# Two-layer modulated transformer trunk with attention, convolution and gated feed-forward

A Trainium2 kernel in Tile, and a series of changes to it. Each change is traced through the code, then its result is given.

The kernel runs two layers over 512 latent and 256 context tokens, with features on the 128 partitions and tokens along the free dimension. Each fp32 operand of `group_steps` is split into a `hi` and a `lo` F32R tile, and `group_steps` adds three products in PSUM to recover precision. A start phase follows the `START` list to build modulation, the first norm and the first key/value tiles `kv0`; each layer then runs GQA, neighbourhood attention, a gated convolution, a merge and a feed-forward in the chunks of `HID_CHUNKS`. Tiles share slots by tag, such as 31 of tag `u`, six of `U`, and PSUM tags `mm`, `s`, `t`, `o` with 3, 2, 2 and 1. Semaphore waits come from the tracked reads and writes of each tile, the DRAM tiles `crow`, `xd`, `gd` and `od` included.

## The inputs

The reference program's inputs, by name, type and shape:

~~~text
x: float32 [1, 512, 1024]
c: float32 [1, 1024]
ctx: float32 [1, 256, 1024]
c_ctx: float32 [1024]
w_mod: float32 [2, 1024, 6144]
b_mod: float32 [2, 6144]
norm1_g: float32 [2, 1024]
norm2_g: float32 [2, 1024]
w_in: float32 [2, 1024, 6400]
conv_w: float32 [2, 31, 512]
conv_b: float32 [2, 512]
conv_ln_g: float32 [2, 512]
conv_ln_b: float32 [2, 512]
w_conv_out: float32 [2, 512, 1024]
na_rpb: float32 [2, 8, 15, 31]
w_na_out: float32 [2, 512, 1024]
q_norm_g: float32 [2, 64]
k_norm_g: float32 [2, 64]
w_gqa_out: float32 [2, 512, 1024]
w_out: float32 [2, 1024, 1024]
w_ffn_in: float32 [2, 1024, 5632]
w_ffn_out: float32 [2, 2816, 1024]
final_g: float32 [1024]
~~~

## The kernel

This version passes the check below. Parts that the changes do not touch are left out, as marked.

~~~python
from contextlib import ExitStack
import concourse.bass as bass
import concourse.tile as tile
from concourse import mybir
from concourse._compat import with_exitstack
from concourse.masks import make_identity
F32 = mybir.dt.float32
F32R = mybir.dt.float32r
AF = mybir.ActivationFunctionType
ALU = mybir.AluOpType
AX = mybir.AxisListType
PSUM = bass.MemoryType.PSUM
DRAM = bass.MemoryType.DRAM
PE = mybir.EngineType.PE
SP = mybir.EngineType.SP
P = 128
DEPTH = 2
D = 1024
KT = D // P
SEQ = 512
CTX = 256
TOK = SEQ + CTX
EPS = 1e-6
NEG = -1e30
NPRE = 3
NB = 4
SKEW = 3
NHID = 22
HID_CHUNKS = ((0, 8), (8, 7), (15, 7))
TAPS = 31
PAD = 15
START = (
    "x0 lA0 x1 x2 q0 tA0 lA1 q1 k0 x3 a1 q2 x4 a2 tA1 lA2 q3 x5 a3 q4 x6 a4 tA2 lA3 q5 x7 a5 q6 a6 lB0 "
    "tA3 q7 lB1 fA a7 lB2 hB0 r0 hB1 eB0 lB3 FA r1 v0 eB1 r2 tB0 hB3 lC0 GA tB1 eB3 W0 lC1 tB2 r3 hC0 lC2 "
    "tB3 U0 hC1 lC3 r4 eC0 fB lD0 hC2 FB eC1 lD1 r5 tC0 eC2 tC1 hD0 v1 d0 tC2 ED0 hD1 lD2 GB tC3 d1 n0 "
    "lD3 W1 N0 tD0 fC N1 H0 FC eD1 n1 hD2 g0 m0 H1 d2 tD1 hD3 eD2 j0 n2 g1 m1 H2 eD3 tD2 j1 d3 k1 tD3 m2 "
    "n3 g2 fD N3 d4 H3 FD GC j2 GD m3 n4 g3 d5 H4 U1 j3 n5 H5 m4 g4 d6 M5 j4 d7 n6 g5 H6 j5 n7 m6 g6 H7 "
    "m7 j6 g7 j7")
SPLIT = "B0 B1 B3 C0 C1 C2 D0 D1 D2 D3".split()
MOD_DVE = (0, 1, 3)
BEFORE = ('k0 g0 v0 b3 b2 b5 q0 g1 b3 g2 s0 v1 s1 b5 v2 b3 s2 g3 q1 b15 v3 s3',
          'g0 v0 k0 g1 v1 b2 q0 g2 s0 b5 b3 v2 b6 s1 g3 s2 v3 q1 s3 b15')
GATES_GQA = ((8, 9, 24), (2, 10, 22))
GATES_NA = ((2, 7, 2, 2), (6, 5, 7, 6))
SHARES = ((0.45, 0.45, 0.95, 1.05), (0.35, 0.55, 0.75, 1.0))
UNITS_AHEAD = (1.5, 3)
UNITS_LEFT = (3, 3)
PACE = ((0.91, 1.15), (0.89, 1.3))
SEG0_AT = ((7, 15), (10, 16), (5, 9), (5, 12))
SEG0_EVERY = (2, 2, 2, 2)
SEG1_AT = ((3, 5), (1, 4), (5, 16))
JOIN_AT = (2, None, 2)
LOW_PART = (('pdpppdpp', 'pdddppdp'), ('dppppppp', 'pppddppd'), ('dppppppd', 'dppddpdp'))
MOD_SPLIT = 8
MOD_STEPS = 17
V_N1, V_N2, V_CB, V_LG, V_LB, V_CW, V_BM = 0, 8, 16, 20, 24, 28, 152
V_LAYER = 200
V_FINAL = DEPTH * V_LAYER
NVEC = V_FINAL + 8
def f32(ap):
    return ap.bitcast(F32)
@with_exitstack
def trunk(es: ExitStack, tc: tile.TileContext, xin, cvec, vecs, gq, rope, wmod_s, wmod_t, w_in, w_gqa,
          rpb, w_br, w_out, w_fi, w_fo, out):
    nc = tc.nc
    act, dve, pool, pe, dma = nc.scalar, nc.vector, nc.gpsimd, nc.tensor, nc.sync
    cp = es.enter_context(tc.tile_pool(name="const", bufs=1))
    mp = es.enter_context(tc.tile_pool(name="main", bufs=1))
    dp = es.enter_context(tc.tile_pool(name="spill", bufs=1, space=DRAM))
    pp = es.enter_context(tc.tile_pool(name="psum", bufs=1, space=PSUM))
    def unit(name, dt=F32):
        return mp.tile([P, TOK], dt, tag="u", bufs=31, name=name)
    def wide(name, dt=F32):
        return mp.tile([P, 816], dt, tag="U", bufs=6, name=name)
    def small(name, n):
        return mp.tile([P, n], F32, tag="sm%d" % n, bufs=8, name=name)
    PS_BUFS = dict(mm=3, s=2, t=2, o=1)
    def psum(tag, name):
        return pp.tile([P, 512], F32, tag=tag, bufs=PS_BUFS[tag], name=name)
    turn = [0]
    def psum_any(name):
        turn[0] += 1
        return psum(("mm", "s", "mm", "s", "s")[turn[0] % 5], name)
    ident = cp.tile([P, P], F32, name="ident")
    make_identity(nc, ident)
    ones = cp.tile([P, P], F32, name="ones")
    dve.memset(ones, 1.0)
    mhalf = cp.tile([P, 24], F32, name="mhalf")
    dve.memset(mhalf, -0.5)
    cT = cp.tile([P, KT, 2], F32, name="cT")
    dma.dma_start(cT, cvec)
    vec = cp.tile([P, NVEC], F32, name="vec")
    dma.dma_start(vec, vecs)
    cs = cp.tile([P, KT, 2], F32, name="cs")
    cth = cp.tile([P, KT, 2], F32, name="cth")
# ... lines 96 to 98 left out
    cs4 = cp.tile([P, KT, 4], F32R, name="cs4")
    dve.tensor_copy(cs4[:, :, 0:2], cs)
    dve.tensor_sub(cs4[:, :, 2:4], cs, f32(cs4[:, :, 0:2]))
    cs0 = cp.tile([P, KT, 4], F32, name="cs0")
    dve.memset(cs0, 0.0)
    dve.tensor_copy(cs0[:, :, 0:2], cs)
    sel = cp.tile([4, 2], F32, name="sel")
    dve.tensor_add(sel, ident[0:4, 0:2], ident[0:4, 2:4])
    mods = [cp.tile([P, 48, 2], F32, name="mods%d" % l) for l in range(DEPTH)]
    scl1 = [cp.tile([P, KT, 2], F32, name="scl1_%d" % l) for l in range(DEPTH)]
    scl2 = [cp.tile([P, KT, 2], F32, name="scl2_%d" % l) for l in range(DEPTH)]
    cb = cp.tile([P, 2, D], F32, name="cb")
    crow = dp.tile([KT, 2, P], F32, name="crow")
    hlb = cp.tile([P, DEPTH * 4], F32, name="hlb")
# ... lines 113 to 115 left out
    xd = dp.tile([KT, P, TOK], F32, name="xd")
    gd = [dp.tile([24, P, TOK], F32, name="gd%d" % l) for l in range(DEPTH)]
    od = [dp.tile([8, P, TOK], F32, name="od%d" % l) for l in range(DEPTH)]
    def lv(l, off, n=1):
        b = l * V_LAYER + off
        return vec[:, b:b + n]
    last_lo = [None]
    def raw_w(src, n):
        raw = mp.tile([P, 1024], F32, tag="wraw", bufs=2, name="wraw")
        dma.dma_start(raw[:, :n], src)
        return raw
    def split_w(raw, n):
        hi = mp.tile([P, 1024], F32R, tag="whi", bufs=3, name="whi")
        lo = mp.tile([P, 1024], F32R, tag="wlo", bufs=3, name="wlo")
        act.copy(hi[:, :n], raw[:, :n])
        last_lo[0] = dve.tensor_sub(lo[:, :n], raw[:, :n], f32(hi[:, :n])).ins
        return hi, lo
    def load_w(src, n):
        return split_w(raw_w(src, n), n)
    def load_wk(src, k):
        hi, lo = load_w(src, k * P)
        return (hi[:, :k * P].rearrange("p (k f) -> p k f", k=k),
                lo[:, :k * P].rearrange("p (k f) -> p k f", k=k))
    def group_steps(ps, wk, ah, al, c0, c1):
        n = len(ah)
        i = 0
        for k in range(n):
            for w, a in ((wk[0], ah), (wk[0], al), (wk[1], ah)):
                pe.matmul(ps[:, :c1 - c0], w[:, k, :], a[k][:, c0:c1], start=i == 0, stop=i == 3 * n - 1)
                i += 1
            yield 3 * (c1 - c0)
    def drain(steps):
        for _ in steps:
            pass
    def group(*args):
        drain(group_steps(*args))
    def mods_rest(l, blk, nv=2):
        st = {}
        f0 = blk * 4
        def piece(i, v):
            if i == 0 and v == 0:
                st["s"] = small("ms", 8)
            if v == 0:
                raw = st["raw"] = mp.tile([P, D], F32, tag="mraw", bufs=2, name="mraw")
                dma.dma_start(raw, wmod_t[l, f0 + i])
            raw = st["raw"]
            o = raw if v == nv - 1 else mp.tile([P, D], F32, tag="mprod", bufs=1, name="mprod")
            c = v * 4 + i
            dve.scalar_tensor_tensor(o, raw, 1.0, cb[:, v, :], ALU.mult, ALU.mult, accum_out=st["s"][:, c:c + 1])
        def fin():
            dve.tensor_tensor(mods[l][:, f0:f0 + 4, 0:nv],
                              st["s"].rearrange("p (v i) -> p i v", v=2)[:, :, 0:nv],
                              lv(l, V_BM + f0, 4).unsqueeze(2).broadcast_to([P, 4, nv]), ALU.add)
        return [lambda i=i, v=v: piece(i, v) for i in range(4) for v in range(nv)] + [fin]
    def make_scale(dst, l, goff, m0, nv=2):
        for v in range(nv):
            dve.scalar_tensor_tensor(dst[:, :, v], mods[l][:, m0:m0 + 8, v], 1.0, lv(l, goff, 8),
                                     ALU.add, ALU.mult)
    def col_power(acc, offs, scale, name):
        n = len(offs)
        ps = psum("t", "ss")
        for j, o in enumerate(offs):
            pe.matmul(ps[:, j:j + 1], acc[:, o:o + P], ones[:, 0:1], start=True, stop=True)
        return power(ps, n, scale, name)
    def power(ps, n, scale, name):
        v = small(name + "v", 24)
        dve.tensor_scalar(v[:, :n], ps[:, :n], scale, EPS, ALU.mult, ALU.add)
        r = small(name + "r", 24)
        pool.tensor_tensor(r[:, :n], v[:, :n], mhalf[:, :n], ALU.pow)
        return r
    def bcast_diag(r, n):
        dg = unit("dg")
        dve.tensor_tensor(dg[:, :n * P].rearrange("p (n t) -> p n t", t=P),
                          ident.unsqueeze(1).broadcast_to([P, n, P]),
                          r[:, :n].unsqueeze(2).broadcast_to([P, n, P]), ALU.mult)
        return dg
    def bcast_mm(dg, n, tag, name):
        res = []
        for c0 in range(0, n * P, 512):
            c1 = min(c0 + 512, n * P)
            ps = psum(tag, name)
            pe.matmul(ps[:, :c1 - c0], ones, dg[:, c0:c1], start=True, stop=True)
            res.append((ps, c0, c1))
        return res
    def bcast_cols(r, n, tag, name):
        return bcast_mm(bcast_diag(r, n), n, tag, name)
    def square_acc(xt, acc, f, c0, c1):
        if f == 0:
            act.activation(acc[:, c0:c1], xt[:, c0:c1], AF.Square)
        else:
            sq = unit("sq")
            act.activation(sq[:, c0:c1], xt[:, c0:c1], AF.Square)
            dve.tensor_add(acc[:, c0:c1], acc[:, c0:c1], sq[:, c0:c1])
    def seg_sums(acc, c0, c1):
        return col_power(acc, [c0 + j * P for j in range((c1 - c0) // P)], 1.0 / D, "n")
    def norm_seg(xts, r, seg, l, scl, m0, H, pat):
        c0, c1, v = seg
        ps = bcast_cols(r, (c1 - c0) // P, "s", "nbc")[0][0]
# ... lines 214 to 231 left out
    def pump(n):
        while n > 0 and active:
            if next(active[0], 0) == 0:
                active.pop(0)
            n -= 1
    def pump_all():
        while active:
            pump(1)
# ... lines 240 to 255 left out
    def begin(steps):
        active.append(steps)
        pump(1)
    def skewed_out(segs, T, load, mul, done, norms, at, every):
        s0, s1 = segs
        whole = segs if s0[2] != s1[2] else [(0, T, 0)]
# ... lines 262 to 277 left out
    def ranges(T):
        return [(c0, min(c0 + 512, T)) for c0 in range(0, T, 512)]
    BOTH = [(0, SEQ, 0), (SEQ, TOK, 1)]
    w2_first, w2_raw = [], []
    with (tc.tile_pool(name="start", bufs=1) as sp,
# ... lines 283 to 287 left out
        FIRST_F = dict(A=8, B=0, C=12, D=4)
        def load_block(b, k):
            raw = blk[b][k] = sp.tile([P, 1024], F32, tag="sraw", bufs=9, name="sraw")
            dma.dma_start(raw, wmod_s[FIRST_F[b] // 4, k])
        def split_hi(b, k):
            hi = blk[b]["h%d" % k] = sp.tile([P, 1024], F32R, tag="shi", bufs=3, name="shi")
            act.copy(hi, blk[b][k])
        def split_lo(b, k, eng):
            lo = blk[b]["l%d" % k] = mp.tile([P, D], F32R, tag="mraw", bufs=2, name="slo")
            eng.tensor_sub(lo, blk[b][k], f32(blk[b]["h%d" % k]))
        def mul_block(b, kk):
            q = blk[b]
            if kk == 0:
                q["ps"] = psum("t" if b == "D" else "mm", "mps")
            parts = [(cs4, q["h%d" % kk]), (cs4, q["l%d" % kk])] if b + str(kk) in SPLIT else [(cs0, q[kk])]
            for i in range(2):
                k = kk * 2 + i
                for j, (c, w) in enumerate(parts):
                    pe.matmul(q["ps"][0:4, :], c[:, k, :], w[:, i * 512:i * 512 + 512],
                              start=k + j == 0, stop=k == KT - 1 and j == len(parts) - 1)
        def end_block(b, step):
            q = blk[b]
            f0 = FIRST_F[b]
            if step == "f":
                q["row"] = sp.tile([4, 512], F32, tag="srow", bufs=2, name="srow")
                act.copy(q["row"], q["ps"][0:4, :])
            elif step == "F":
                q["po"] = psum("t", "mpo")
                for i in range(4):
                    pe.matmul(q["po"][:, 2 * i:2 * i + 2], q["row"][:, i * P:i * P + P], sel, start=True, stop=True)
            else:
                dve.tensor_tensor(mods[0][:, f0:f0 + 4, :], q["po"][:, 0:8].rearrange("p (i v) -> p i v", v=2),
                                  lv(0, V_BM + f0, 4).unsqueeze(2).broadcast_to([P, 4, 2]), ALU.add)
                if f0 >= 8:
                    f = f0 - 8
                    for v in range(2):
                        dve.scalar_tensor_tensor(scl1[0][:, f:f + 4, v], mods[0][:, f0:f0 + 4, v], 1.0,
                                                 lv(0, V_N1 + f, 4), ALU.add, ALU.mult)
        def vec_rows(i):
            if i == 0:
                ps = psum("t", "ct")
                pe.transpose(ps[0:2 * KT, 0:P], cs.rearrange("p k v -> p (k v)"), ident)
                row = sp.tile([2 * KT, P], F32, tag="crows", bufs=1, name="crows")
                act.copy(row, ps[0:2 * KT, 0:P])
                dma.dma_start(crow.rearrange("k v p -> (k v) p"), row)
            else:
                for v in range(2):
                    dma.dma_start(cb[:, v, :].rearrange("q (k p) -> q k p", k=KT),
                                  crow[:, v, :].unsqueeze(0).broadcast_to([P, KT, P]))
        def load_x(f):
            xts.append(unit("x0"))
            dma.dma_start(xts[f], xin[f])
        def square(f):
            sqs[f] = acc if f == 0 else unit("sq")
            act.activation(sqs[f], xts[f], AF.Square)
        rb = unit("rb")
        def r_part(i):
            if i == 0:
                st["ss"] = psum("t", "ss")
                for j in range(TOK // P):
                    pe.matmul(st["ss"][:, j:j + 1], acc[:, j * P:j * P + P], ones[:, 0:1], start=True, stop=True)
            elif i == 1:
                st["v"] = small("nv", 24)
                dve.tensor_scalar(st["v"][:, :6], st["ss"][:, :6], 1.0 / D, EPS, ALU.mult, ALU.add)
            elif i == 2:
                st["r"] = small("nr", 24)
                pool.tensor_tensor(st["r"][:, :6], st["v"][:, :6], mhalf[:, :6], ALU.pow)
            elif i == 3:
                st["dg"] = bcast_diag(st["r"], TOK // P)
            elif i == 4:
                st["bc"] = bcast_mm(st["dg"], TOK // P, "s", "nbc")
            else:
                for ps, c0, c1 in st["bc"]:
                    act.copy(rb[:, c0:c1], ps[:, :c1 - c0])
        def xr_part(k, eng):
            xr[k] = unit("xr")
            eng.tensor_mul(xr[k], xts[k], rb)
        def modulate(k, eng):
            t = xr[k]
            for c0, c1, v in BOTH:
                sc, sh = scl1[0][:, k, v:v + 1], mods[0][:, k, v:v + 1]
                if v == 0 and k in MOD_DVE:
                    if eng is dve:
                        dve.tensor_scalar(t[:, c0:c1], t[:, c0:c1], sc, sh, ALU.mult, ALU.add)
                elif eng is act:
                    act.activation(t[:, c0:c1], t[:, c0:c1], AF.Identity, bias=sh, scale=sc)
        def norm_hi(k):
            h = unit("hh", F32R)
            act.copy(h, xr[k])
            H[0].append(h)
        def norm_low(k, eng):
            lo = unit("hl", F32R)
            eng.tensor_sub(lo, xr[k], f32(H[0][k]))
            H[1].append(lo)
        kv0 = []
        def kv_part(k, low):
            if not kv0:
                kv0.extend(psum(q, "gq") for q in ("mm", "s", "s", "mm", "mm", "o"))
            wh, wl = w2_first[k // 4]
            o = (k % 4) * 256
            for t, ps in enumerate(kv0):
                for i, (a, w) in enumerate(((H[1], wh),) if low else ((H[0], wh), (H[0], wl))):
                    pe.matmul(ps[:, :256], a[k][:, t * P:(t + 1) * P], w[:, o:o + 256],
                              start=k + i == 0 and not low, stop=k == KT - 1 and low)
        def kv_hi(i):
            hi = mp.tile([P, 1024], F32R, tag="whi", bufs=3, name="whi")
            lo = mp.tile([P, 1024], F32R, tag="wlo", bufs=3, name="wlo")
            act.copy(hi, w2_raw[i])
            w2_first.append((hi, lo))
        def kv_lo(i):
            hi, lo = w2_first[i]
            last_lo[0] = dve.tensor_sub(lo, w2_raw[i], f32(hi)).ins
# ... lines 400 to 423 left out
    for l in range(DEPTH):
        last = l == DEPTH - 1
        TQ = SEQ if last else TOK
        NTQ = TQ // P
        segs = [(0, 256, 0), (256, SEQ, 0)] if last else BOTH
        bg = []
        def bg_step(n, after=None):
            with tc.issue_after(after or last_lo[0]):
                while n > 0 and bg:
                    b = bg.pop(0)
                    if b is None:
                        return
                    b()
                    n -= 1
        def bg_all():
            while bg:
                bg_step(len(bg))
        hh, hl = H
        mrg = {}
        def load_branch(sl):
            yield 0
            h, lo, o = unit("aoh", F32R), unit("aol", F32R), unit("aor")
            dma.dma_start(o[:, :TQ], od[l][sl - 4, :, :TQ])
            act.copy(h[:, :TQ], o[:, :TQ])
            dve.tensor_sub(lo[:, :TQ], o[:, :TQ], f32(h[:, :TQ]))
            mrg["o", sl] = (h, lo)
        def branch(f, b):
            fp, fi = f // 2, f % 2
            if fi == 0 or ("w", fp, b) not in mrg:
                mrg["w", fp, b] = load_wk(w_br[l, b, fp], 8)
            w = mrg["w", fp, b]
# ... lines 455 to 457 left out
            tg = unit("tg")
            dma.dma_start(tg[:, :TQ], gd[l][b * 8 + f, :, :TQ])
            wk = (w[0][:, fi * 4:fi * 4 + 4, :], w[1][:, fi * 4:fi * 4 + 4, :])
            src = [mrg["o", b * 4 + k] for k in range(4)]
            for c0, c1 in ranges(TQ):
                ps = psum_any("br")
                yield from group_steps(ps, wk, [q[0] for q in src], [q[1] for q in src], c0, c1)
                if b == 0:
                    dve.scalar_tensor_tensor(y[:, c0:c1], tg[:, c0:c1], 1.0, ps[:, :c1 - c0], ALU.add, ALU.mult)
                else:
                    dve.scalar_tensor_tensor(tg[:, c0:c1], tg[:, c0:c1], 1.0, ps[:, :c1 - c0], ALU.add, ALU.mult)
                    pool.tensor_add(y[:, c0:c1], y[:, c0:c1], tg[:, c0:c1])
        with tc.tile_pool(name="att%d" % l, bufs=1) as ap:
            FIRST = ("mm", "s", "s", "mm", "s")
            def load_gqa(ch):
                return [load_w(w_gqa[l, ch, i], 1024) for i in range(2)]
            def gqa_steps(ps, w2, t):
                i = 0
                for k in range(KT):
                    wh, wl = w2[k // 4]
                    o = (k % 4) * 256
                    for a, w in ((hh, wh), (hh, wl), (hl, wh)):
                        pe.matmul(ps[:, :256], a[k][:, t * P:(t + 1) * P], w[:, o:o + 256],
                                  start=i == 0, stop=i == 3 * KT - 1)
                        i += 1
                    yield 3 * 256
            if l:
                w2 = load_gqa(2)
                kv0 = [psum(q, "gq") for q in ("mm", "mm", "mm", "o", "s", "t")]
                hooks = weave([gqa_steps(kv0[t], w2, t) for t in range(4)],
                              dict(zip(SEG1_AT[1], norms[1])))
                for a in sorted(hooks):
                    hooks[a]()
                pump_all()
                weave([gqa_steps(kv0[t], w2, t) for t in (4, 5)], {})
                manual.__exit__(None, None, None)
            gt = ap.tile([P, 4, 64], F32, tag="gt", bufs=1, name="gt")
            dma.dma_start(gt, gq[l])
            rraw = unit("rraw")
            dma.dma_start(rraw, rope)
            rr = rraw.rearrange("p (t z d) -> p t z d", t=6, z=2)
            tabs = []
            for i, sc in ((0, 0.125), (2, 1.0)):
                tb = unit("rtab")
                tv = tb.rearrange("p (t z d) -> p t z d", t=6, z=2)
                for z in range(2):
                    g = gt[:, i + z, :].unsqueeze(1).broadcast_to([P, 6, 64])
                    dve.scalar_tensor_tensor(tv[:, :, z, :], rr[:, :, z, :], sc, g, ALU.mult, ALU.mult)
                tabs.append(tv)
            def rope_norm(raw, tok0, ntok, nh, tab, eng=dve):
                n = ntok * nh
                sq = unit("rsq")
                act.activation(sq[:, :n * 64], raw[:, :n * 64], AF.Square)
                ss = small("rss", 24)
                dve.tensor_reduce(ss[:, :n], sq[:, :n * 64].rearrange("p (n d) -> p n d", d=64), AX.X, ALU.add)
                dve.tensor_scalar(ss[:, :n], ss[:, :n], 1.0 / 64, EPS, ALU.mult, ALU.add)
                r = small("rr", 24)
                pool.tensor_tensor(r[:, :n], ss[:, :n], mhalf[:, :n], ALU.pow)
                rv = raw.rearrange("p (n d) -> p n d", d=64)
                r4 = raw.rearrange("p (t h d) -> p t h d", t=ntok, h=nh)
                tb = unit("rtb")
                t4 = tb[:, :n * 64].rearrange("p (t h d) -> p t h d", t=ntok, h=nh)
                nlat = 0
                for t in range(ntok):
                    if tok0 + t >= 4:
                        continue
                    nlat += 1
                    x5 = r4[:, t].rearrange("p h (z s d) -> p h z s d", z=2, s=2)
                    y5 = t4[:, t].rearrange("p h (z s d) -> p h z s d", z=2, s=2)
                    s5 = tab[:, tok0 + t, 1, :].rearrange("p (z s d) -> p z s d", z=2, s=2)
                    for s in range(2):
                        dve.tensor_tensor(
                            y5[:, :, :, s, :], x5[:, :, :, 1 - s, :],
                            s5[:, :, s, :].unsqueeze(1).broadcast_to([P, nh, 2, 16]), ALU.mult)
                for t in range(ntok):
                    cc = tab[:, tok0 + t, 0, :].unsqueeze(1).broadcast_to([P, nh, 64])
                    dve.tensor_tensor(r4[:, t], r4[:, t], cc, ALU.mult)
                if nlat:
                    w = nlat * nh * 64
                    dve.tensor_add(raw[:, :w], raw[:, :w], tb[:, :w])
                eng.tensor_tensor(rv, rv, r[:, :n].unsqueeze(2).broadcast_to([P, n, 64]), ALU.mult)
            def split2(ps, hi, lo, c0, c1, scale=None):
                n = c1 - c0
                if scale is None:
                    act.copy(hi[:, c0:c1], ps[:, :n])
                    dve.tensor_sub(lo[:, c0:c1], ps[:, :n], f32(hi[:, c0:c1]))
                else:
                    act.activation(hi[:, c0:c1], ps[:, :n], AF.Copy, scale=scale)
                    dve.scalar_tensor_tensor(lo[:, c0:c1], ps[:, :n], scale, f32(hi[:, c0:c1]),
                                             ALU.mult, ALU.subtract)
            def stack_q(hi, lo, T):
                res = []
                for h in range(2):
                    q = unit("qs", F32R)
                    dma.dma_start(f32(q)[0:64, :T], f32(hi)[h * 64:h * 64 + 64, :T])
                    dma.dma_start(f32(q)[64:128, :T], f32(lo)[h * 64:h * 64 + 64, :T])
                    res.append(q)
                return res
            def stack_k(hi, lo):
                res = []
                for h in range(2):
                    pr = []
                    for src in (hi, lo):
                        k = unit("ks", F32R)
                        dma.dma_start(f32(k)[0:64], f32(src)[h * 64:h * 64 + 64])
                        dma.dma_start(f32(k)[64:128], f32(src)[h * 64:h * 64 + 64])
                        pr.append(k)
                    res.append(pr)
                return res
            def transpose_pair(src, T, tag):
                hi = unit("th", F32R)
                lo = unit("tl", F32R)
                for c0, c1 in ranges(T):
                    ps = psum(tag, "tp")
                    for t in range(c0 // P, c1 // P):
                        pe.transpose(ps[:, t * P - c0:t * P - c0 + P], src(t), ident)
                    split2(ps, hi, lo, c0, c1)
                return hi, lo
            kraw = unit("kraw")
            gv = [unit("gv", F32R).rearrange("p (t h z d) -> p t h z d", t=3, h=2, z=2) for _ in range(2)]
            for t in range(6):
                ps = kv0[t]
                act.copy(kraw[:, t * P:(t + 1) * P], ps[:, 0:P])
                vps = ps[:, P:2 * P].rearrange("p (h d) -> p h d", h=2)
                act.copy(gv[t // 3][:, t % 3, :, 0, :], vps)
                dve.tensor_tensor(gv[t // 3][:, t % 3, :, 1, :], vps, f32(gv[t // 3][:, t % 3, :, 0, :]),
                                  ALU.subtract)
            rope_norm(kraw, 0, 6, 2, tabs[1])
            gk = []
            def turn_k():
                gk.extend(stack_k(*transpose_pair(lambda t: kraw[:, t * P:(t + 1) * P], TOK, "s")))
            gq_st = {}
            plan = []
            def next_w():
                while len(plan) > 0 and len(ready) < 2:
                    ready.append(plan.pop(0)())
                return ready.pop(0)
            ready = []
            def gqa_q_chunk(ch):
                steps = []
                def tok(t):
                    if t == 0:
                        gq_st["w"] = load_gqa(ch) if ch == 0 else next_w()
                        gq_st["raw"] = [unit("qraw") for _ in range(2)]
                    ps = psum(FIRST[t % 5] if ch == 0 else "mm", "gq")
                    yield from gqa_steps(ps, gq_st["w"], t)
                    act.copy(gq_st["raw"][t // 3][:, (t % 3) * 256:(t % 3) * 256 + 256], ps[:, :256])
                def turn_pair(pr):
                    yield 0
                    raw = gq_st["raw"]
                    hi, lo = transpose_pair(
                        lambda t: raw[t // 3][:, (t % 3) * 256 + pr * P:(t % 3) * 256 + pr * P + P], TQ,
                        "s" if ch == 0 else "mm")
                    gq_st[ch * 2 + pr] = stack_q(hi, lo, TQ)
                def tok_fin(t):
                    yield from tok(t)
                    if t in (2, NTQ - 1):
                        n = t % 3 + 1
                        rope_norm(gq_st["raw"][t // 3][:, :n * 256], t // 3 * 3, n, 4, tabs[0], pool if ch else dve)
                return ([lambda t=t: tok_fin(t) for t in range(NTQ)],
                        [lambda pr=pr: turn_pair(pr) for pr in range(2)])
            q0 = gqa_q_chunk(0)
            for step in q0[0]:
                drain(step())
            UW = TQ + 2 * PAD + (0 if last else PAD)
            YW = UW - 2 * PAD
            utiles, ytiles = [], []
            def utile(name):
                return wide(name)[:, :UW]
            def conv_taps(j, t):
                if t == 0:
                    ytiles.append(utile("y"))
                u, y = utiles[j], ytiles[j]
                w = lv(l, V_CW + j * TAPS + t)
                if t == 0:
                    dve.tensor_scalar(y[:, :YW], u[:, 0:YW], w, lv(l, V_CB + j), ALU.mult, ALU.add)
                else:
                    dve.scalar_tensor_tensor(y[:, :YW], u[:, t:t + YW], w, y[:, :YW], ALU.mult, ALU.add)
            sgs = {}
            def glu_gate(j):
                sg = sgs[j] = unit("sg")
                wk = load_wk(w_in[l, 4 + j], KT)
                for c0, c1 in ranges(TQ):
                    ps = psum("mm", "ga")
                    group(ps, wk, hh, hl, c0, c1)
                    act.activation(sg[:, c0:c1], ps[:, :c1 - c0], AF.Tanh, scale=0.5)
                    dve.tensor_scalar(sg[:, c0:c1], sg[:, c0:c1], 0.5, 0.5, ALU.mult, ALU.add)
# ... lines 645 to 665 left out
            def ln_bcast(dg, name):
                bc = bcast_mm(dg, len(offs), "mm", "lbc")
                t = utile(name)
                act.copy(t[:, 0:SEQ], bc[0][0][:, 0:SEQ])
                if not last:
                    pool.memset(t[:, SEQ:SEQ + PAD], 0.0)
                    act.copy(t[:, SEQ + PAD:YW], bc[1][0][:, 0:CTX])
                return t
            def ln_mean():
                s = utile("lns")
                dve.tensor_add(s[:, :YW], ytiles[0][:, :YW], ytiles[1][:, :YW])
                dve.tensor_add(s[:, :YW], s[:, :YW], ytiles[2][:, :YW])
                dve.tensor_add(s[:, :YW], s[:, :YW], ytiles[3][:, :YW])
                ln["s"] = s
            def ln_mean2():
                s = ln["s"]
                ps = psum("t", "lnm")
                for j, o in enumerate(offs):
                    pe.matmul(ps[:, j:j + 1], s[:, o:o + P], ones[:, 0:1], start=True, stop=True)
                m = small("lnmean", 24)
                dve.tensor_scalar(m[:, :len(offs)], ps[:, :len(offs)], 1.0 / 512, None, ALU.mult)
                ln["m"] = bcast_diag(m, len(offs))
            def ln_mean3():
                ln["mean"] = ln_bcast(ln["m"], "lnmb")
# ... lines 690 to 699 left out
            def unit_sq():
                if "sq" not in ln:
                    ln["sq"] = ln["mean2"] = utile("lnsq")
                return ln["sq"]
            def ln_rstd():
                ln["r"] = bcast_diag(col_power(ln["ss"], offs, 1.0 / 512, "ln"), len(offs))
            def ln_rstd2():
                ln["rb"] = ln_bcast(ln["r"], "lnrb")
# ... lines 708 to 719 left out
                def v4(t):
                    return t[:, 0:SEQ].rearrange("p (h r c) -> p h r c", h=8, r=8)
# ... lines 722 to 755 left out
                def k_part(r):
                    if r[0] == 0:
                        st["w"] = next_w()
                        st["hi"], st["lo"] = unit("nkh", F32R), unit("nkl", F32R)
                    ps = psum("mm", "nk")
                    yield from group_steps(ps, st["w"], hh, hl, *r)
                    split2(ps, st["hi"], st["lo"], *r)
                    if r[1] == TOK:
                        na_st["k", p] = stack_k(st["hi"], st["lo"])
                def v_part(r):
                    if r[0] == 0:
                        st["w"] = next_w()
                        st["v"] = unit("nvf")
                    ps = psum("mm", "nv")
                    yield from group_steps(ps, st["w"], hh, hl, *r)
                    act.copy(st["v"][:, r[0]:r[1]], ps[:, :r[1] - r[0]])
# ... lines 772 to 784 left out
                def steps(part, w, T):
                    return [(r, (lambda: load_wk(w_in[l, w], KT)) if r[0] == 0 else None, part) for r in ranges(T)]
                return (steps(k_part, 12 + p, TOK) + steps(q_part, 8 + p, TQ), steps(v_part, 16 + p, TOK), vt)
            def gate(g):
                st = {}
                def part(r):
                    if r[0] == 0:
                        st["w"] = next_w()
                    ps = psum("mm", "gt")
                    yield from group_steps(ps, st["w"], hh, hl, *r)
                    t = ap.tile([P, 512], F32, tag="gtan", bufs=2, name="gtan")
                    act.activation(t[:, :r[1] - r[0]], ps[:, :r[1] - r[0]], AF.Tanh, scale=0.5)
                    dma.dma_start(gd[l][g, :, r[0]:r[1]], t[:, :r[1] - r[0]])
                def first():
                    return load_wk(w_in[l, 20 + g], KT)
                return [(r, first if r[0] == 0 else None, part) for r in ranges(TQ)]
            st_o = {}
            def unit_s(u, qi):
                K = u["k"]
                qt = u["qt"][qi]
                qc = slice(qt * P, qt * P + P)
                pt = ap.tile([P, TOK], F32, tag="p", bufs=4, name="pt")
                sm = small("sm", 4)
                nm = small("nm", 4)
                Q = u["q"]
                def score(o, k0, k1, split=False):
                    for i in range(2):
                        k = K[i][:, k0:k1]
                        if split:
                            k = k.rearrange("p (t c) -> p t c", c=P)[:, 0:4:3, :]
                        pe.matmul(o, Q[:, qc], k, start=i == 0, stop=i == 1)
# ... lines 816 to 850 left out
            def unit_t(u, qi):
                nk = u["w"] // P
                if qi == 0:
                    u["pT"] = [ap.tile([P, 1536], F32R, tag="pT", bufs=3, name=n)[:, :2 * nk * P].rearrange(
# ... lines 855 to 869 left out
            def unit_v(u):
# ... lines 871 to 891 left out
                if u["new"]:
                    st_o["o"] = ap.tile([P, TOK], F32, tag="oe", bufs=2, name="oe")
# ... lines 894 to 896 left out
                tmp = ap.tile([P, 512], F32, tag="oh", bufs=1, name="oh")
# ... lines 898 to 919 left out
            def gqa_get(p, sub):
                def get(u):
                    kv = p // 2
                    u["q"] = gq_st[p][sub]
                    u["k"] = gk[kv]
                    k0 = 4 if u["kind"] == "ctx" else 0
                    u["v"] = lambda k: gv[(k + k0) // 3][:, (k + k0) % 3, kv]
                    u["h"] = kv
                return get
            bias_st = {}
            def na_get(p, sub):
                def get(u):
# ... lines 932 to 940 left out
                    if u["jp"] == 0:
                        bias_st["b"] = ap.tile([P, 2, 256], F32, tag="bias", bufs=2, name="bias")
# ... lines 943 to 1016 left out
            def fill_to(n):
                while done[0] < n:
                    advance()
            def pull(cols):
                while spent[0] < cols:
                    if advance() is None:
                        return
            def start(i, qi):
                if i >= nu:
                    return
                u = units[i]
                if qi == 0:
                    fill_to(need[u["need"]])
                    u["get"](u)
                unit_s(u, qi)
# ... lines 1032 to 1065 left out
        with tc.tile_pool(name="mrg%d" % l, bufs=1) as gp:
# ... lines 1067 to 1077 left out
            for f in range(KT):
# ... lines 1079 to 1083 left out
                h = gp.tile([P, TOK], F32R, tag="yhl", bufs=16, name="yh")
                lo = gp.tile([P, TOK], F32R, tag="yhl", bufs=16, name="yl")
# ... lines 1086 to 1092 left out
            H = [], []
            NL, XT, AC = l, xts, acc
            def load_o(f):
                return load_wk(w_out[l, f], KT)
            def mul_o(f, wk, seg):
                c0, c1, _ = seg
                xo = mrg["xo", f, c0] = gp.tile([P, SEQ], F32, tag="xo", bufs=2, name="xo")
                dma.dma_start(xo[:, :c1 - c0], xin[f, :, c0:c1] if l == 0 else xd[f, :, c0:c1])
                ps = mrg["po", f, c0] = psum_any("wo")
                yield from group_steps(ps, wk, yh, yl, c0, c1)
            def done_o(f, seg):
                c0, c1, v = seg
                dve.scalar_tensor_tensor(XT[f][:, c0:c1], mrg["po", f, c0][:, :c1 - c0], mods[l][:, 16 + f, v:v + 1],
                                         mrg["xo", f, c0][:, :c1 - c0], ALU.mult, ALU.add)
                square_acc(XT[f], AC, f, c0, c1)
            def norms_of(segs, scl, m0, nl, pats):
                res = []
                for q in segs:
                    st = {}
                    res.append((lambda q=q, st=st: st.update(r=seg_sums(AC, q[0], q[1])),
                                lambda q=q, st=st: begin(norm_seg(XT, st["r"], q, nl, scl, m0, H, pats[q[0] > 0]))))
                return res
            manual = tc.manual_schedule(engines={PE})
# ... lines 1116 to 1119 left out
        with tc.tile_pool(name="ffn%d" % l, bufs=1) as fp_:
            if not last:
                for blk in (10, 11):
                    bg += mods_rest(0, blk)
                for blk in range(10):
                    bg += mods_rest(1, blk, 2 if blk < 4 else 1)
                    if blk == 3:
                        bg.append(lambda: make_scale(scl1[1], 1, V_N1, 8))
                    if blk == 9:
                        bg.append(lambda: make_scale(scl2[1], 1, V_N2, 32, 1))
            else:
                for blk in (10, 11):
                    bg += mods_rest(1, blk, 1)
            slots = [6 if last else 3 * (NHID - 7) + 8 * 2]
            hid = {}
            def hidden(i):
                if i not in hid:
                    hid[i] = dict(sg=fp_.tile([P, TOK], F32, tag="sg", bufs=2, name="sg"),
                                  h=fp_.tile([P, TOK], F32R, tag="hid", bufs=14, name="hidh"),
                                  lo=wide("hidl", F32R) if i % 2 else
                                  fp_.tile([P, TOK], F32R, tag="hid", bufs=14, name="hidl"))
                return hid[i]
            def gate_f(i, c0, c1, tag=None):
                d = hidden(i)
                if "wg" not in d:
                    d["wg"] = load_wk(w_fi[l, i, 0], KT)
                ps = psum(tag, "fg") if tag else psum_any("fg")
                yield from group_steps(ps, d["wg"], hh, hl, c0, c1)
                act.activation(d["sg"][:, c0:c1], ps[:, :c1 - c0], AF.Silu)
            def up_f(i, c0, c1, tag=None):
                d = hidden(i)
                if "wu" not in d:
                    d["wu"] = load_wk(w_fi[l, i, 1], KT)
                ps = psum(tag, "fu") if tag else psum_any("fu")
                yield from group_steps(ps, d["wu"], hh, hl, c0, c1)
                sg, h, lo = d["sg"], d["h"], d["lo"]
                dve.tensor_mul(sg[:, c0:c1], ps[:, :c1 - c0], sg[:, c0:c1])
                act.copy(h[:, c0:c1], sg[:, c0:c1])
                d["done"] = dve.tensor_sub(lo[:, c0:c1], sg[:, c0:c1], f32(h[:, c0:c1])).ins
            def load_f(f):
                wk = load_wk(w_fo[l, f, :, k0:k0 + nk, :], nk)
                bg_step(-(-len(bg) // max(1, slots[0])))
                slots[0] -= 1
                return wk
            def mul_f(f, wk, seg):
                c0, c1, _ = seg
                ps = mrg["pf", f, c0] = psum_any("fo")
                yield from group_steps(ps, wk, gh, gl, c0, c1)
            def done_f(f, seg):
                c0, c1, v = seg
                dve.scalar_tensor_tensor(XT[f][:, c0:c1], mrg["pf", f, c0][:, :c1 - c0], mods[l][:, 40 + f, v:v + 1],
                                         XT[f][:, c0:c1], ALU.mult, ALU.add)
                if lastc:
                    square_acc(XT[f], AC, f, c0, c1)
                    if last and c1 == SEQ and f > 0:
                        gain(f - 1)
                    if not last and v == 0:
                        dma.dma_start(xd[f, :, c0:c1], XT[f][:, c0:c1])
            for ci, (k0, nk) in enumerate(HID_CHUNKS):
                lastc = ci == len(HID_CHUNKS) - 1
# ... lines 1180 to 1209 left out
                AC = unit("acc")
                bg_all()
                H = [], []
# ... lines 1213 to 1217 left out
                    def gain(k):
                        x = XT[k][:, segs[1][0]:SEQ]
                        act.activation(x, x, AF.Copy, scale=vec[:, V_FINAL + k:V_FINAL + k + 1])
# ... lines 1221 to 1250 left out
def layout(i):
    import numpy as np
    L = DEPTH
    a = {k: np.asarray(v) for k, v in i.items()}
    perm = np.arange(SEQ).reshape(8, 8, 8).transpose(1, 0, 2).reshape(-1)
    def c(t):
        return np.ascontiguousarray(t)
    def fm(t):
        return t.T.reshape(KT, P, -1)
# ... lines 1260 to 1262 left out
    def cols(t, n):
        return t.reshape(n, P).T
# ... lines 1265 to 1290 left out
    def ftiles(w):
        n = w.shape[2] // P
        return w.reshape(L, KT, P, n, P).transpose(0, 3, 2, 1, 4).reshape(L, n, P, KT * P)
# ... lines 1294 to 1318 left out
def kernel(**inputs):
# ... lines 1320 to 1324 left out
    args = {k: nc.dram_tensor(k, v.shape, mybir.dt.from_np(v.dtype), kind="ExternalInput").ap()
            for k, v in arrays.items()}
    args["out"] = nc.dram_tensor("out", (KT, P, SEQ), F32, kind="ExternalOutput").ap()
# ... lines 1328 to 1335 left out
~~~

## The check

Each version is built for the chip and then run in the instruction-level simulator with its race detector on. The run must end, and the outputs must be finite and agree with the reference within bounds. A version can fail by a data race (a PSUM bank conflict among them), a semaphore race, a deadlock, NaN or inf, wrong values, a read of memory that it has not written, or a refusal by the build. The simulator fills memory that was never written with NaN and refuses most reads of bytes that still belong to an earlier tile. Tile gives a tile its slot at its first write; tiles of one tag take their slots in the order in which the code first writes them, while other ready work may be reordered; a deadlock over slots is found when the kernel is built.

## Change 1, to the kernel above

~~~diff
--- before.py
+++ after.py
@@ -30,12 +30,12 @@
 TAPS = 31
 PAD = 15
 START = (
-    "x0 lA0 x1 x2 q0 tA0 lA1 q1 k0 x3 a1 q2 x4 a2 tA1 lA2 q3 x5 a3 q4 x6 a4 tA2 lA3 q5 x7 a5 q6 a6 lB0 "
-    "tA3 q7 lB1 fA a7 lB2 hB0 r0 hB1 eB0 lB3 FA r1 v0 eB1 r2 tB0 hB3 lC0 GA tB1 eB3 W0 lC1 tB2 r3 hC0 lC2 "
-    "tB3 U0 hC1 lC3 r4 eC0 fB lD0 hC2 FB eC1 lD1 r5 tC0 eC2 tC1 hD0 v1 d0 tC2 ED0 hD1 lD2 GB tC3 d1 n0 "
-    "lD3 W1 N0 tD0 fC N1 H0 FC eD1 n1 hD2 g0 m0 H1 d2 tD1 hD3 eD2 j0 n2 g1 m1 H2 eD3 tD2 j1 d3 k1 tD3 m2 "
-    "n3 g2 fD N3 d4 H3 FD GC j2 GD m3 n4 g3 d5 H4 U1 j3 n5 H5 m4 g4 d6 M5 j4 d7 n6 g5 H6 j5 n7 m6 g6 H7 "
-    "m7 j6 g7 j7")
+    "lA0 x0 x1 lA1 x2 q0 tA0 q1 x3 lA2 a1 q2 x4 a2 tA1 k0 q3 x5 lA3 a3 q4 x6 a4 tA2 q5 x7 a5 q6 a6 lB0 "
+    "tA3 q7 lB1 fA a7 lB2 hB0 r0 hB1 eB0 lB3 k2 FA r1 v0 eB1 r2 tB0 hB3 lC0 GA tB1 eB3 W0 lC1 tB2 r3 hC0 "
+    "lC2 tB3 U0 hC1 lC3 r4 eC0 fB lD0 hC2 FB eC1 lD1 r5 tC0 eC2 tC1 hD0 v1 d0 tC2 ED0 hD1 lD2 GB tC3 d1 "
+    "n0 lD3 W1 N0 tD0 fC N1 H0 FC eD1 n1 hD2 g0 m0 H1 d2 tD1 hD3 eD2 j0 n2 g1 m1 H2 eD3 tD2 j1 d3 k1 tD3 "
+    "m2 n3 g2 fD N3 d4 H3 FD GC j2 GD m3 n4 g3 d5 H4 U1 j3 n5 H5 m4 g4 d6 j4 m5 d7 n6 g5 H6 j5 n7 m6 g6 "
+    "H7 m7 j6 g7 j7")
 SPLIT = "B0 B1 B3 C0 C1 C2 D0 D1 D2 D3".split()
 MOD_DVE = (0, 1, 3)
 BEFORE = ('k0 g0 v0 b3 b2 b5 q0 g1 b3 g2 s0 v1 s1 b5 v2 b3 s2 g3 q1 b15 v3 s3',
@@ -329,7 +329,9 @@
                 pe.transpose(ps[0:2 * KT, 0:P], cs.rearrange("p k v -> p (k v)"), ident)
                 row = sp.tile([2 * KT, P], F32, tag="crows", bufs=1, name="crows")
                 act.copy(row, ps[0:2 * KT, 0:P])
-                dma.dma_start(crow.rearrange("k v p -> (k v) p"), row)
+                st["row"] = row
+            elif i == 2:
+                dma.dma_start(crow.rearrange("k v p -> (k v) p"), st["row"])
             else:
                 for v in range(2):
                     dma.dma_start(cb[:, v, :].rearrange("q (k p) -> q k p", k=KT),
@@ -468,7 +470,7 @@
                     dve.scalar_tensor_tensor(tg[:, c0:c1], tg[:, c0:c1], 1.0, ps[:, :c1 - c0], ALU.add, ALU.mult)
                     pool.tensor_add(y[:, c0:c1], y[:, c0:c1], tg[:, c0:c1])
         with tc.tile_pool(name="att%d" % l, bufs=1) as ap:
-            FIRST = ("mm", "s", "s", "mm", "s")
+            FIRST = ("s", "t", "mm", "mm") if l else ("t", "t", "mm", "s", "mm", "s")
             def load_gqa(ch):
                 return [load_w(w_gqa[l, ch, i], 1024) for i in range(2)]
             def gqa_steps(ps, w2, t):
@@ -496,14 +498,6 @@
             rraw = unit("rraw")
             dma.dma_start(rraw, rope)
             rr = rraw.rearrange("p (t z d) -> p t z d", t=6, z=2)
-            tabs = []
-            for i, sc in ((0, 0.125), (2, 1.0)):
-                tb = unit("rtab")
-                tv = tb.rearrange("p (t z d) -> p t z d", t=6, z=2)
-                for z in range(2):
-                    g = gt[:, i + z, :].unsqueeze(1).broadcast_to([P, 6, 64])
-                    dve.scalar_tensor_tensor(tv[:, :, z, :], rr[:, :, z, :], sc, g, ALU.mult, ALU.mult)
-                tabs.append(tv)
             def rope_norm(raw, tok0, ntok, nh, tab, eng=dve):
                 n = ntok * nh
                 sq = unit("rsq")
@@ -582,6 +576,14 @@
                 act.copy(gv[t // 3][:, t % 3, :, 0, :], vps)
                 dve.tensor_tensor(gv[t // 3][:, t % 3, :, 1, :], vps, f32(gv[t // 3][:, t % 3, :, 0, :]),
                                   ALU.subtract)
+            tabs = []
+            for i, sc in ((0, 0.125), (2, 1.0)):
+                tb = unit("rtab")
+                tv = tb.rearrange("p (t z d) -> p t z d", t=6, z=2)
+                for z in range(2):
+                    g = gt[:, i + z, :].unsqueeze(1).broadcast_to([P, 6, 64])
+                    dve.scalar_tensor_tensor(tv[:, :, z, :], rr[:, :, z, :], sc, g, ALU.mult, ALU.mult)
+                tabs.append(tv)
             rope_norm(kraw, 0, 6, 2, tabs[1])
             gk = []
             def turn_k():
@@ -599,7 +601,7 @@
                     if t == 0:
                         gq_st["w"] = load_gqa(ch) if ch == 0 else next_w()
                         gq_st["raw"] = [unit("qraw") for _ in range(2)]
-                    ps = psum(FIRST[t % 5] if ch == 0 else "mm", "gq")
+                    ps = psum(FIRST[t] if ch == 0 else "mm", "gq")
                     yield from gqa_steps(ps, gq_st["w"], t)
                     act.copy(gq_st["raw"][t // 3][:, (t % 3) * 256:(t % 3) * 256 + 256], ps[:, :256])
                 def turn_pair(pr):
~~~

The change reorders `START` with a new `k2` step, gives that step `vec_rows`' store to `crow`, picks new PSUM tags in `FIRST`, indexed by `t`, and builds `tabs` after the `kv0` copies. Two things are to be checked: whether `k0`, `k2` and `k1` write and read `crows` and `crow` in that order, and whether each `FIRST[t]` exists and names a tag whose slot comes free.

Step 0 of `vec_rows` fills the `crows` tile by `act.copy(row, ps[0:2 * KT, 0:P])` and keeps it as `st["row"]`; step 2 stores it to `crow`; step 1 loads `cb` from `crow`. The new `START` has `k0` after `tA1`, `k2` after `lB3` and `k1` after `d3`. `crows` has one slot for its one tile, and both dependencies run through tracked tiles, so each reader waits for its writer. The other moves keep each `x` before its `q` and `lA0` to `lA3` before `tA0` to `tA3`; `M5`, now `m5`, comes after `j4` and still before `j5`.

`NTQ` is 6 in layer 0 and 4 in layer 1, the lengths of the two `FIRST` tuples, so `FIRST[t]` exists for every `t`. Layer 0's `kv0` fills three `mm`, two `s` and one `o` slot; queries 0 and 1 use the two `t` slots. The next four, `mm`, `s`, `mm`, `s`, follow the copies of `kv0` into `kraw` and `gv`. Layer 1's `kv0` leaves one `s` and one `t` slot for queries 0 and 1; two `mm` slots then come from copied tiles. These copies wait for earlier matmuls and for the `u` slots of `kraw` and `gv`; with 16 tiles of `hh` and `hl`, `rraw` and the later two `rtab` that makes 22 of 31. `tabs` still precedes its first reader, `rope_norm(kraw, 0, 6, 2, tabs[1])`.

Verdict: it passes the check.

Result: the version passed the check.

## Change 2, on top of change 1

~~~diff
--- before.py
+++ after.py
@@ -329,9 +329,7 @@
                 pe.transpose(ps[0:2 * KT, 0:P], cs.rearrange("p k v -> p (k v)"), ident)
                 row = sp.tile([2 * KT, P], F32, tag="crows", bufs=1, name="crows")
                 act.copy(row, ps[0:2 * KT, 0:P])
-                st["row"] = row
-            elif i == 2:
-                dma.dma_start(crow.rearrange("k v p -> (k v) p"), st["row"])
+                dma.dma_start(crow.rearrange("k v p -> (k v) p"), row)
             else:
                 for v in range(2):
                     dma.dma_start(cb[:, v, :].rearrange("q (k p) -> q k p", k=KT),
~~~

The change puts the store to `crow` back into step 0 of `vec_rows` and removes the branch for step 2, while `START` keeps its `k2` entry. Two things are to be checked: whether the branch that `k2` now takes reads `crow` only after step 0 has written it, and whether `cb` holds the right rows for `mods_rest` after both `k2` and `k1`.

In step 0 `act.copy` fills `row` and the store to `crow` follows in the same call. `START` has `k0` after `tA1`, `k2` after `lB3` and `k1` after `d3`; with its branch gone, `k2` takes `else`, as `k1` does. Store and loads are all issued from `nc.sync`, and the Trainium skill's page "DMA: Bandwidth & Descriptors" says that one queue does not order a DMA behind an earlier one whose bytes it reads. The order here comes from `crow`, a tile of pool `spill`: every load reads what the store wrote, so it waits for the store's completion.

Row `2 * k + v` of `row` is the transpose of `cs[:, k, v]`, so each load puts `cs[p, k, v]` at column `k * 128 + p` of `cb[:, v, :]`. `k2` writes both halves of `cb`, and `k1` writes the same 1024 values per half again. The second write of a half is tracked behind the first and behind any reader between them. `mods_rest` therefore reads the right row whichever load came last.

Verdict: it passes the check.

Result: the version passed the check.

## Change 3, to the kernel above

~~~diff
--- before.py
+++ after.py
@@ -1130,15 +1130,18 @@
             else:
                 for blk in (10, 11):
                     bg += mods_rest(1, blk, 1)
-            slots = [6 if last else 3 * (NHID - 7) + 8 * 2]
+            chunks = HID_CHUNKS[l]
+            slots = [6 if last else (NHID - 3) + 8 * 5]
             hid = {}
             def hidden(i):
                 if i not in hid:
                     hid[i] = dict(sg=fp_.tile([P, TOK], F32, tag="sg", bufs=2, name="sg"),
-                                  h=fp_.tile([P, TOK], F32R, tag="hid", bufs=14, name="hidh"),
-                                  lo=wide("hidl", F32R) if i % 2 else
-                                  fp_.tile([P, TOK], F32R, tag="hid", bufs=14, name="hidl"))
+                                  h=fp_.tile([P, TOK], F32R, tag="hid", bufs=HB, name="hidh") if last or i % 4 == 0
+                                  else wide("hidh", F32R)[:, :TOK],
+                                  lo=fp_.tile([P, TOK], F32R, tag="hid", bufs=HB, name="hidl")
+                                  if i % (2 if last else 4) == 0 else wide("hidl", F32R)[:, :TOK])
                 return hid[i]
+            HB = 14 if last else 2
             def gate_f(i, c0, c1, tag=None):
                 d = hidden(i)
                 if "wg" not in d:
~~~

The change sets `chunks` from `HID_CHUNKS[l]`, alters the `slots` count, and divides the hidden tiles anew between tag `hid`, with `HB` slots, and `wide`. Two things are to be checked: whether tags `hid` and `U` can hold every `h` and `lo` tile of one chunk until `mul_f` has read it, and whether all `bg` pieces run before layer 1 reads `mods[1]`.

`HID_CHUNKS[0]` is the pair (0, 8), bound to `chunks`, while `for ci, (k0, nk) in enumerate(HID_CHUNKS):` still walks chunks of 8, 7 and 7. In layer 0 `last` is false and `HB` is 2. Hidden index 0 puts `h` and `lo` into `hid`: 2 of 2. Indices 1, 2 and 3 put theirs into `U` through `wide`: 6 of 6. Index 4 has `i % 4 == 0`, so `act.copy(h[:, c0:c1], sg[:, c0:c1])` in `up_f` needs a third `hid` slot, and index 5 a seventh of `U`.

Index 0's slots return after the last `mul_f` group of the chunk has read them. Each group sums all eight indices, so even the first group waits for index 4. The copy waits for the slot, the slot for `mul_f`, and `mul_f` for the copy: 16 tiles face 8 slots, and the circle is closed. `sg`, with two slots, stays held by indices 4 and 5, which stops index 6 as well.

`slots`, now 19 + 40 = 59 in layer 0, is the divisor by which `load_f` paces the `bg` pieces, and `bg_all()` pops the rest. The circle in `hid` decides.

Verdict: it deadlocks.

Result: the version deadlocked.

~~~text
DeadlockException: Deadlock detected!
Tile mraw_9520 (needed by I-9521, InstDMACopy from kernel.py::160) is waiting for a slot of tag 'mraw' (without tag= or offset=, a tile's tag is its name) of pool 'main' (bufs=2); all of that tag's slots are held by mraw_9385, mraw_9392.
Tile hidh_9263 (needed by I-9355, InstTensorCopy from kernel.py::1160) is waiting for a slot of tag 'hid' of pool 'ffn0' (bufs=2); all of that tag's slots are held by hidh_8685, hidl_8686.
Tile hidh_9398 (needed by I-9490, InstTensorCopy from kernel.py::1160) is waiting for a slot of tag 'U' of pool 'main' (bufs=6); all of that tag's slots are held by hidh_8720, hidh_8994, hidh_9129, hidl_8721, hidl_8995, hidl_9130.
[cut]
~~~
